# A change to a kernel

A Trainium2 kernel in raw Bass. Each change is traced through the code before it is run; then its result is given, and at the end why.

## The inputs

From the reference program:

~~~python
D_MODEL = 1024
BATCH = 1
SEQ = 1024
DEPTH = 2
DEC_BATCH = 8
DEC_SEQ = 16
PAST_LEN = 256
CHUNK = 64
N_EVEN = (DEPTH + 1) // 2
N_ODD = DEPTH // 2
EPS = 1e-6
F32 = jnp.float32
FOX_HEADS = 8
FOX_HEAD_DIM = 64
FOX_WIDTH = FOX_HEADS * FOX_HEAD_DIM
FOX_QBLOCK = 128
FOX_F_BIAS = 4.0
ML_HEADS = 4
ML_HEAD_DIM = 128
ML_WIDTH = ML_HEADS * ML_HEAD_DIM
ML_CONV = 4
ML_F_BIAS = 3.0
GLA_HEADS = 4
GLA_DK = 128
GLA_DV = 256
GLA_KW = GLA_HEADS * GLA_DK
GLA_VW = GLA_HEADS * GLA_DV
GLA_RANK = 16
GLA_TAU = 16.0
D_FF = 4 * D_MODEL
EVEN_SPLITS = (FOX_WIDTH, FOX_WIDTH, FOX_WIDTH, FOX_HEADS,
               2 * ML_WIDTH, ML_WIDTH, ML_WIDTH, ML_HEADS, ML_HEADS)
EVEN_IN = 3 * FOX_WIDTH + FOX_HEADS + 4 * ML_WIDTH + 2 * ML_HEADS
ODD_SPLITS = (GLA_KW, GLA_KW, GLA_VW, GLA_VW, GLA_RANK)
ODD_IN = 2 * GLA_KW + 2 * GLA_VW + GLA_RANK
kernel_name = "fox_mlstm_gla_streaming_step"
_drawn_inputs = setup_inputs
def setup_inputs(seed: int = 0) -> dict:
    key = jax.random.key(seed)
    ks = iter(jax.random.split(key, 32))
    def nrm(shape, scale=1.0):
        return jax.random.normal(next(ks), shape, F32) * scale
    D = D_MODEL
    return {
        "x_prompt": nrm((BATCH, SEQ, D)),
        "x_sample": nrm((DEC_BATCH, DEC_SEQ, D)),
        "cache_fox_k": nrm((N_EVEN, DEC_BATCH, PAST_LEN, FOX_HEADS, FOX_HEAD_DIM)),
        "cache_fox_v": nrm((N_EVEN, DEC_BATCH, PAST_LEN, FOX_HEADS, FOX_HEAD_DIM)),
        "cache_fox_logf": jax.nn.log_sigmoid(FOX_F_BIAS + nrm((N_EVEN, DEC_BATCH, PAST_LEN, FOX_HEADS))),
        "state_mlstm_c": nrm((N_EVEN, DEC_BATCH, ML_HEADS, ML_HEAD_DIM, ML_HEAD_DIM), 0.5),
        "state_mlstm_n": nrm((N_EVEN, DEC_BATCH, ML_HEADS, ML_HEAD_DIM), 0.5),
        "state_mlstm_m": nrm((N_EVEN, DEC_BATCH, ML_HEADS)),
        "state_mlstm_conv": nrm((N_EVEN, DEC_BATCH, ML_CONV - 1, 2 * ML_WIDTH)),
        "state_gla_s": nrm((N_ODD, DEC_BATCH, GLA_HEADS, GLA_DK, GLA_DV)),
        "norm_mix": 1.0 + nrm((DEPTH, D), 0.05),
        "norm_ffn": 1.0 + nrm((DEPTH, D), 0.05),
        "norm_final": 1.0 + nrm((D,), 0.05),
        "w_in_even": nrm((N_EVEN, D, EVEN_IN), D ** -0.5),
        "b_fox_f": FOX_F_BIAS + nrm((N_EVEN, FOX_HEADS), 0.5),
        "conv_w_ml": nrm((N_EVEN, ML_CONV, 2 * ML_WIDTH), ML_CONV ** -0.5),
        "conv_b_ml": nrm((N_EVEN, 2 * ML_WIDTH), 0.02),
        "b_ml_i": nrm((N_EVEN, ML_HEADS), 0.1),
        "b_ml_f": ML_F_BIAS + nrm((N_EVEN, ML_HEADS), 0.5),
        "g_ml": 1.0 + nrm((N_EVEN, ML_WIDTH), 0.05),
        "w_in_odd": nrm((N_ODD, D, ODD_IN), D ** -0.5),
        "w_gla_a2": nrm((N_ODD, GLA_RANK, GLA_KW), GLA_RANK ** -0.5),
        "b_gla_a": nrm((N_ODD, GLA_KW), 0.02),
        "g_gla": 1.0 + nrm((N_ODD, GLA_VW), 0.05),
        "w_out": nrm((DEPTH, D, D), D ** -0.5),
        "w_ff1": nrm((DEPTH, D, D_FF), D ** -0.5),
        "w_ff2": nrm((DEPTH, D_FF, D), D_FF ** -0.5),
    }
def setup_inputs(seed=0):
    import zlib
    import numpy as np
    out = dict(_drawn_inputs(seed))
    spreads = {}
    factors = {'cache_fox_logf': 2.783, 'b_gla_a': 5.824, 'g_gla': 3.23}
    for name, (base, spread) in spreads.items():
        noise = np.random.default_rng([zlib.crc32(name.encode()), seed]).standard_normal(out[name].shape)
        drawn = base * np.exp(spread * noise) if base else spread * noise
        out[name] = __import__('jax').numpy.asarray(drawn.astype(out[name].dtype))
    for name, factor in factors.items():
        out[name] = (out[name] * factor).astype(out[name].dtype)
    return out
~~~

## The kernel

This version passes the check below. Parts that the changes do not touch are left out, as marked.

~~~python
from contextlib import ExitStack
import numpy as np
import concourse.bass as bass
from concourse import mybir
F32 = mybir.dt.float32
F32R = mybir.dt.float32r
ALU = mybir.AluOpType
ACT = mybir.ActivationFunctionType
AX = mybir.AxisListType
P = 128
D = 1024
KC = D // P
SEQ, NSEQ, STEP, PAST = 1024, 8, 16, 256
T = SEQ + NSEQ * STEP
NT = T // P
PT = SEQ // P
GN = T // 3
FH, FD = 8, 64
MH, MD = 4, 128
# ... lines 20 to 22 left out
SLAB = 2048
# ... lines 24 to 36 left out
    same = (a // STEP) == (b // STEP)
# ... lines 38 to 48 left out
    sel = np.zeros((P, 8, P), np.float32)
# ... lines 50 to 68 left out
def streaming_step(nc, i, o, scratch, park_mo, park_mv, park_gv, park_cb):
    ctx = ExitStack()
    with ctx:
        def sb(name, shape):
            return ctx.enter_context(nc.sbuf_tensor(name, shape, F32))
        def sem(name):
            return ctx.enter_context(nc.semaphore(name))
# ... lines 76 to 85 left out
        lend = sb("lend", [P, 4 * SLAB])
        split = nc.alloc_sbuf_tensor_at("split", [P, 2, 2, SLAB], F32R, offset=at_split)
        masks = sb("masks", [P, C_N])
        sel = sb("sel", [P, 8, P])
        spare = sb("spare", [P, 2048])
        glrow = sb("glrow", [P, T])
# ... lines 92 to 96 left out
        ps = ctx.enter_context(nc.psum_tensor("ps", [P, 8, 512], F32))
# ... lines 98 to 102 left out
        def unit(k, n=4608, at=0):
            return span(k * UNIT + at, k * UNIT + at + n)
# ... lines 105 to 110 left out
        ident = mask(C_ID)
        convstate = few(KC * 27).rearrange("p (c n) -> p c n", c=KC)
# ... lines 113 to 121 left out
        pe_stage, act_stage, dve_stage, pool_stage = (sem(n) for n in ("pe_stage", "act_stage", "dve_stage", "pool_stage"))
# ... lines 123 to 127 left out
        gain_in = sem("gain_in")
        out_done = sem("out_done")
# ... lines 130 to 144 left out
            sem("s_" + n) for n in ("kt", "kts", "q", "s", "mx", "p", "pn", "pt", "pts", "o", "oev"))
        rows_in = [sem("rows_in0"), sem("rows_in1")]
# ... lines 147 to 154 stand in the diff
        norm_hi, mix_hi, mix_lo = sem("norm_hi"), sem("mix_hi"), sem("mix_lo")
        piece_out = [sem(f"piece_out{r}") for r in range(3)]
# ... lines 157 to 205 left out
        def enter(eng, stage):
            for s in (pe_stage, act_stage, dve_stage, pool_stage):
                eng.wait_ge(s, stage)
# ... lines 209 to 215 left out
        def tokens(k):
            return wide(k).rearrange("p (n d) -> p n d", n=NT)
# ... lines 218 to 224 left out
        MQ, MK, FK, FQ = fm(4), fm(5), fm(6), fm(7)
        FV, MO = tm(0, 512), fm(6)
        MV = unit(1, NT * MH * 129).rearrange("p (n h d) -> p n h d", n=NT, h=MH)
# ... lines 228 to 234 left out
        GQ, GKT, GG, GVT, CB = fm(6), fm(7), features(2), tokens(0), fm(4)
# ... lines 236 to 268 left out
        def scaled(dve, k, n):
# ... lines 270 to 274 left out
            dve.scalar_tensor_tensor(out=xs[:, n % 2], in0=x[:, n], scalar=rstd[:, n:n + 1], in1=gain_,
                                     op0=ALU.mult, op1=ALU.mult).then_inc(xs_ready, 1)
# ... lines 277 to 365 left out
        def as_groups(row):
            return row.rearrange("p (g t) -> p g t", g=3)
        def out_act(act, layer, sources, own):
            base = (OUT0, OUT1)[layer]
            if layer:
# ... lines 371 to 376 stand in the diff
                if n == 0:
                    hi_of(act, base + 1, free=True)
            for m in range(2, 5):
                hi_of(act, base + m)
            norm_tiles_act(act, 2 * layer + 1, own, w_add, 4 * NT * layer + 3 * NT)
# ... lines 382 to 388 stand in the diff
                pe.wait_ge(lo_ready, s + 1)
                for n in range(NT):
                    j = c * NT + n
                    if c == 0:
                        pe.wait_ge(mix_lo, NT * layer + n + 1)
# ... lines 394 to 404 stand in the diff
                    dve.wait_ge(x_in[j // 3], x_count(j // 3, 2, layer))
                xx = x[:, j % NT, (j // NT) * COLS:(j // NT + 1) * COLS]
                dve.tensor_tensor(xx, xx, ps[:, j % 4, 0:COLS], ALU.add).then_inc(w_add, 1)
            for n in range(NT):
                t = slice(n * P, (n + 1) * P)
                dve.wait_ge(mix_hi, NT * layer + n + 1)
                for c, src in enumerate(sources):
                    last = dve.tensor_tensor(part(4)[:, 4 * c:4 * c + 4, t], src[:, :, t],
                                             part(0)[:, 4 * c:4 * c + 4, t], ALU.subtract)
# ... lines 414 to 421 stand in the diff
        YBANK = (6, 7, 3, 4, 5, 0, 1, 2)
        YLAG = 4
        HTMP_ = (spare[:, 0:T], glrow[:, :])
# ... lines 425 to 506 left out
        def mlp_dve(dve, layer, x, hid):
            def body(blk, last):
                for j in range(HC):
                    tmp = HTMP_[j % 2]
                    dve.wait_ge(ff_relu, blk * HC + (layer * FF // P + j + 1))
                    dve.tensor_tensor(tmp, tmp, tmp, ALU.mult).then_inc(ff_sq, 1)
                    dve.wait_ge(ff_hi, blk * HC + (layer * FF // P + j + 1))
                    dve.tensor_tensor(hid[1][:, j], tmp, hid[0][:, j], ALU.subtract).then_inc(ff_lo, 1)
                def add(j, bank):
# ... lines 516 to 518 left out
                    dve.tensor_tensor(xx, xx, ps[:, bank, :], ALU.add).then_inc(ff_add, 1)
# ... lines 520 to 527 left out
            def final_tiles(add):
                for n in range(NT + 1):
# ... lines 530 to 539 left out
                    dve.scalar_tensor_tensor(out=unit(0, D, (m % 4) * D), in0=x[:, m], scalar=rstd[:, m:m + 1],
                                             in1=norm_parts(4)[2], op0=ALU.mult, op1=ALU.mult).then_inc(y_ready, 1)
# ... lines 542 to 554 left out
        SSQ, DEN, HSC = (few(NT * MH).rearrange("p (n h) -> p n h", n=NT) for _ in range(3))
# ... lines 556 to 569 left out
        def take(n):
            place[0] += n
            return span(place[0] - n, place[0])
# ... lines 573 to 576 left out
        QB = [take(640) for _ in range(2)]
        LOG_F = [take(384).rearrange("p (j r) -> p j r", j=3) for _ in range(2)]
        LNEW, SP, SPT_, PLF = take(128), take(384), take(384), take(128)
        SPT = SPT_.rearrange("p (j r) -> p j r", j=3)
        assert place[0] <= base2 + 2 * UNIT
        LATER = spare[:, 0:1152].rearrange("p (j k) -> p j k", j=3)
        place[0] = base2
        def take_heads(n):
            return [take(512).rearrange("p (h t) -> p h t", h=MH) for _ in range(n)]
# ... lines 586 to 600 stand in the diff
        place[0] = 5 * UNIT
        LA = take(512).rearrange("p (h t) -> p h t", h=GH)
        QE = take(512).rearrange("p (h t) -> p h t", h=GH)
        KS2 = [take(512).rearrange("p (h t) -> p h t", h=GH) for _ in range(2)]
        DIFF = [take(512).rearrange("p (h t) -> p h t", h=GH) for _ in range(4)]
        assert place[0] <= 6 * UNIT
        KST = glrow[:, 512:1024].rearrange("p (h t) -> p h t", h=GH)
        SS = spare[:, 0:1024].rearrange("p (h v) -> p h v", h=GH)
        OO = spare[:, 1024:2048].rearrange("p (h v) -> p h v", h=GH)
# ... lines 610 to 651 left out
        def _(sp):
            def place_of(n, chunk):
                return raw[:, n % 2, :].rearrange("p (k n) -> p k n", n=chunk)
            def load(n, src):
                if n >= 2:
                    sp.wait_ge(lo_ready, n - 1)
# ... lines 658 to 662 left out
                else:
                    sp.dma_start(place_of(n, COLS), src).then_inc(raw_in[n % 2], 16)
            def tokens_in(x):
                for g in range(3):
# ... lines 667 to 669 left out
                    if g == 0:
                        sp.wait_ge(param_in, 16 * 6)
                sp.dma_start(x[:, PT], i["x_sample"].rearrange("b t d -> (b t) d")).then_inc(x_in[2], 16)
            sp.dma_start(masks[:, :], i["c_masks"]).then_inc(const_in, 16)
            tokens_in(tokens(4))
            for n, src in enumerate(first_slabs):
                load(n, src)
                if n == GATES0 + 4:
                    for t in range(NT):
                        sp.wait_ge(fkT_taken, t + 1)
                        dst = o["p_fox_k"][0, 0, t * P:(t + 1) * P].rearrange("t h d -> t (h d)") if t < PT \
                            else o["s_fox_k"][0].rearrange("b t h d -> (b t) (h d)")
                        sp.dma_start(dst, FKST).then_inc(fk_out, 16)
                if n == OUT0 + 1:
                    for stage in (pe_stage, act_stage, dve_stage, pool_stage):
                        sp.wait_ge(stage, S_FOX)
                    for r in range(3):
                        sp.wait_ge(piece_out[r], 16 * 2 * NT // 3)
                    rows = o["p_fox_v"][0, 0].rearrange("(n p) h d -> p n (h d)", p=P)
# ... lines 689 to 694 stand in the diff
                    tokens_in(tokens(2))
            def mlp(layer, base):
                w1 = i["w_ff1"][layer].rearrange("(k p) (b n) -> b p k n", p=P, n=COLS)
                w2 = i["w_ff2"][layer].rearrange("(b k p) n -> b p k n", p=P, k=HC)
                with sp.Fori(0, BLOCKS) as blk:
                    for j, w in ((0, w1), (1, w1), (2, w2), (3, w2)):
                        n = base + j
                        sp.wait_ge(lo_ready, blk * 4 + (n - 1))
                        src = w[bass.ds(blk * 2 + j, 1)] if j < 2 else w[bass.ds(blk, 1), :, :, (j - 2) * 512:(j - 1) * 512]
                        src = src.rearrange("o p k n -> (o p) k n")
                        sp.dma_start(place_of(n, COLS if j < 2 else 512), src).then_inc(raw_in[n % 2], 16)
            mlp(0, MLP0)
            for n, src in enumerate(odd_slabs):
                load(ODD + n, src)
                if ODD + n == OUT1 + 1:
                    for stage in (pe_stage, act_stage, dve_stage, pool_stage):
                        sp.wait_ge(stage, S_GLA)
                    for g, (c0, c1) in enumerate(((0, P), (P, 3 * P), (3 * P, T))):
                        sp.dma_start(CB[:, :, c0:c1], park_cb[:, :, c0:c1]).then_inc(cb_back[g], 16)
                        sp.dma_start(GVT[:, 3 * g:3 * g + 3], park_gv[3 * g * P:(3 * g + 3) * P].rearrange("(n p) d -> p n d", p=P)
                                     ).then_inc(gv_back[g], 16)
                    for stage in (pe_stage, act_stage, dve_stage, pool_stage):
                        sp.wait_ge(stage, S_OUT1)
                    for g in range(3):
                        at = slice(3 * g * D, (3 * g + 3) * D)
                        sp.dma_start(wide(6)[:, at], scratch[:, at]).then_inc(x_in[g], 16)
            mlp(1, MLP1)
        @block.gpsimd
        def _(pool):
            outs, pown = [0], [0]
            def put(dst, src):
                outs[0] += 16
                pool.dma_start(dst, src).then_inc(out_done, 16)
            def gain(k):
                pool.dma_start(norm_parts(k)[2], norms[k][3].partition_broadcast(P)).then_inc(gain_in, 16)
# ... lines 730 to 780 left out
            def low_sums(h):
                row = head_rows(h)[1]
# ... lines 783 to 785 left out
                pool.tensor_tensor(k[1][row], FNROW[row], k[0][row], ALU.subtract).then_inc(f_qz, 1)
# ... lines 787 to 794 left out
            low_part(QP[0], FQ, 0).then_inc(f_qz, 1)
# ... lines 796 to 825 left out
            pool.memset(MV[:, :, :, 128:129], 1.0)
            for n in range(NT):
                pool.dma_start(MV[:, n, :, 0:128],
                               park_mv[n * P:(n + 1) * P].rearrange("p (h d) -> p h d", h=MH)).then_inc(back_in, 16)
            leave(pool, pool_stage)
# ... lines 831 to 840 stand in the diff
                    pool.wait_ge(m_o, n - 1)
                pool.tensor_tensor(QG[n % 2], MQ[:, :, n * P:(n + 1) * P], GB[n % 2], ALU.mult).then_inc(m_q, 1)
            def heads_scaled(n):
# ... lines 844 to 875 stand in the diff
            enter(pool, S_FF0)
            gain(2)
            mlp_pool(pool, 0, MLP0)
            leave(pool, pool_stage)
# ... lines 880 to 920 left out
            def state_factors(n):
                t = slice(n * P, (n + 1) * P)
                pool.wait_ge(l_eb, 2 * n + 1)
                pool.tensor_tensor(KS2[n % 2], KS2[n % 2], GKT[:, :, t], ALU.mult).then_inc(l_ks, 1)
                pool.wait_ge(l_eb, 2 * n + 2)
                pool.tensor_tensor(QE, QE, GQ[:, :, t], ALU.mult).then_inc(l_qe, 1)
# ... lines 927 to 953 left out
            pool.wait_ge(out_done, outs[0])
# ... lines 955 to 962 left out
            for n in range(NT):
                pool.wait_ge(y_ready, n + 1)
                dst = o["y_prompt"][0, n * P:(n + 1) * P] if n < PT else o["y_sample"].rearrange("b t d -> (b t) d")
                pool.dma_start(dst, unit(0, D, (n % 4) * D)).then_inc(slot_moved[n % 4], 16)
# ... lines 967 to 969 left out
        def _(pe):
            pe.wait_ge(const_in, 16)
            pe.wait_ge(param_in, 16 * 6)
            pe.transpose(ps[:, 0, 0:56], unit(0, P)[0:56, :], ident[0:56, 0:56]).then_inc(par_tr, 1)
# ... lines 974 to 1101 left out
            def seq_scores(b):
# ... lines 1103 to 1111 left out
                pe.matmul(out[:, 256:384], ident, mask(C_MW + 112 - STEP * b), start=False, stop=True).then_inc(s_s, 1)
# ... lines 1113 to 1125 left out
            def ml_inputs(n):
# ... lines 1127 to 1129 left out
                if n >= 4:
                    pe.wait_ge(h_mix, n - 3)
# ... lines 1132 to 1146 left out
                for h in range(MH):
                    last = pe.transpose(ps[:, 3, h * P:(h + 1) * P], MK[:, h, t], ident)
                last.then_inc(m_kt, 1)
# ... lines 1150 to 1156 stand in the diff
                ml_inputs(n + 1)
                if n >= 2:
                    pe.wait_ge(m_dm, n + 2)
                    heads_turn(n - 2, 0)
                pe.wait_ge(m_a, n + 1)
                pe.wait_ge(m_q, n + 1)
                pe.wait_ge(m_cn, n + 1)
                if n >= 1:
                    pe.wait_ge(m_num, n)
# ... lines 1166 to 1169 left out
                last.then_inc(m_o, 1)
                pe.wait_ge(m_kw, n + 1)
                for h in range(MH):
                    last = pe.matmul(ps[:, 6 + h // 2, (h % 2) * 129:(h % 2 + 1) * 129], KW[n % 2][:, h], MV[:, n, h],
                                     start=True, stop=True)
                last.then_inc(m_u, 1)
            pe.wait_ge(h_mix, PT - 2)
            heads_turn(PT - 2, 0)
            pe.wait_ge(m_cn, PT + 1)
            pe.wait_ge(m_a, PT + 1)
# ... lines 1180 to 1222 stand in the diff
            leave(pe, pe_stage)
            enter(pe, S_PROJ1)
# ... lines 1225 to 1335 left out
                    pe.matmul(state_bank(g), KEB[:, b], GVT[:, PT, h * GV:(h + 1) * GV],
                              start=True, stop=True).then_inc(l_u, 1)
# ... lines 1338 to 1344 stand in the diff
        @block.scalar
        def _(act):
            own = [0]
            rows = unit(0, P)
# ... lines 1349 to 1354 left out
            act.dma_start(unit(0, D, P)[0:24, :], i["state_mlstm_conv"][0].rearrange("b j f -> (b j) f")).then_inc(param_in, 16)
# ... lines 1356 to 1360 left out
            act.wait_ge(dve_stage, 1)
# ... lines 1362 to 1371 left out
            for j in range(20):
# ... lines 1373 to 1389 left out
                elif j < 12:
                    act.activation(as_groups(FQ[:, j - 8]), group(j), ACT.Copy, scale=FD ** -0.5).then_inc(fm_taken, 1)
# ... lines 1392 to 1442 left out
            def high_parts(h):
                r, row = head_rows(h)
# ... lines 1445 to 1447 left out
                act.activation(QP[h % 2][0][r], FQ[r, h // 2, 0:SEQ], ACT.Copy).then_inc(f_kh, 1)
            def high_sums(h):
                row = head_rows(h)[1]
                act.wait_ge(rows_in[h % 2], 16 * (h // 2 + 1))
                act.activation(KP[h % 2][0][row], FNROW[row], ACT.Copy).then_inc(f_nh, 1)
# ... lines 1453 to 1494 left out
            def ml_weights(n):
                act.wait_ge(m_gl, n + 1)
                if n >= 2:
                    act.wait_ge(m_cn, n)
                act.activation(GB[n % 2].rearrange("p h t -> p (h t)"), ps[:, 1, :], ACT.Exp).then_inc(m_g, 1)
# ... lines 1500 to 1503 left out
            def square(n, h):
                return act.activation(HJUNK[:, h], NUM[n % 2][:, h, 0:128], ACT.Square, accum_out=SSQ[:, n, h:h + 1])
            def ml_num(n):
                act.wait_ge(m_o, n + 1)
                if n >= 2:
                    act.wait_ge(h_hs, n - 1)
                act.activation(NUM[n % 2].rearrange("p (b h) d -> p b (h d)", b=2), ps[:, 4:6, 0:258], ACT.Copy).then_inc(m_num, 1)
                act.wait_ge(m_num, n + 1)
                for h in range(MH):
                    last = square(n, h)
                last.then_inc(m_sq, 1)
            def ml_root(n):
                act.wait_ge(h_mean, n + 1)
                link(act, act_own, own, act.activation(HSC[:, n], SSQ[:, n], ACT.Ln))
                act.activation(HSC[:, n], HSC[:, n], ACT.Exp, scale=-0.5).then_inc(h_root, 1)
# ... lines 1519 to 1527 left out
            act.wait_ge(c_ct, 1)
            act.activation(CN_OUT.rearrange("p h t -> p (h t)"), ps[:, 2, :], ACT.Copy)
            act.activation(NOUT[0:4, :], ps[0:4, 3, 0:P], ACT.Copy)
            act.activation(NCOL, ps[:, 3, P:P + 32], ACT.Copy)
# ... lines 1532 to 1555 stand in the diff
            enter(act, S_FF0)
            mlp_act(act, 0, MLP0, HID0, own)
            leave(act, act_stage)
# ... lines 1559 to 1584 left out
            for c in range(8):
# ... lines 1586 to 1590 left out
                act.activation(GG[:, c], GG[:, c], ACT.Copy, scale=g_gla[:, c:c + 1]).then_inc(fm_taken, 1)
# ... lines 1592 to 1602 left out
            def gla_exp_state(n):
# ... lines 1604 to 1611 left out
                else:
                    act.activation(ecl[:, n % 2], cb[:, :, STEP - 1:P:STEP], ACT.Exp).then_inc(l_eb, 1)
# ... lines 1614 to 1651 left out
        def _(dve):
            own = [0]
            def after(ins):
                link(dve, dve_own, own, ins)
# ... lines 1656 to 1772 left out
            def seq_queries(b):
# ... lines 1774 to 1783 left out
                dve.tensor_scalar(LP[:, 2], LNEW, mask(C_IND + b, 1), None, ALU.mult).then_inc(s_q, 1)
            def seq_max(b):
                dve.wait_ge(s_s, b + 1)
                after(dve.tensor_reduce(stat[:, 0:1], ps[:, 2 + b % 2, 0:384], AX.X, ALU.max))
                dve.tensor_scalar(stat[:, 1:2], stat[:, 0:1], -1.0, None, ALU.mult).then_inc(s_mx, 1)
# ... lines 1789 to 1791 left out
            for b in range(NSEQ):
                dve.wait_ge(s_p, b + 1)
                after(dve.reciprocal(stat[:, 3:4], stat[:, 2:3]))
                dve.tensor_scalar(SP, SP, stat[:, 3:4], None, ALU.mult).then_inc(s_pn, 1)
# ... lines 1796 to 1807 left out
            def ml_mask(n):
# ... lines 1809 to 1812 left out
                dve.tensor_tensor(WT, ps[:, 0, :].rearrange("p (h t) -> p h t", h=MH),
                                  mask(m).unsqueeze(1).broadcast_to([P, MH, P]), ALU.add).then_inc(m_dm, 1)
            def ml_products(n):
# ... lines 1816 to 1819 left out
                dve.tensor_tensor(AT[n % 2], WT, ps[:, 2, :].rearrange("p (h t) -> p h t", h=MH), ALU.mult).then_inc(m_a, 1)
                dve.wait_ge(m_kt, n + 1)
                if n == PT:
                    dve.tensor_copy(KW[n % 2].rearrange("p h t -> p (h t)"), ps[:, 3, :]).then_inc(m_kw, 1)
# ... lines 1824 to 1834 left out
            def ml_mean(n):
                dve.wait_ge(m_num, n + 1 if n < PT else PT + MH)
                den, d = NUM[n % 2][:, :, 128:129], DEN[:, n].unsqueeze(2)
                after(dve.scalar_tensor_tensor(out=d, in0=den, scalar=-1.0, in1=den, op0=ALU.mult, op1=ALU.max))
                after(dve.scalar_tensor_tensor(out=DEN[:, n], in0=enmT[:, n], scalar=1e18, in1=DEN[:, n], op0=ALU.min, op1=ALU.max))
                after(dve.scalar_tensor_tensor(out=DEN[:, n], in0=DEN[:, n], scalar=EPS, in1=DEN[:, n], op0=ALU.mult, op1=ALU.mult))
                dve.wait_ge(m_sq, n + 1)
                dve.scalar_tensor_tensor(out=SSQ[:, n], in0=SSQ[:, n], scalar=1.0 / MD, in1=DEN[:, n], op0=ALU.mult,
                                         op1=ALU.add).then_inc(h_mean, 1)
            def ml_mix(n, bank):
                dve.wait_ge(back_in, 16 * NT + 16)
                dve.wait_ge(h_tr, n + 1)
                for h in range(MH):
                    v = MO[:, h, n * P:(n + 1) * P]
                    last = dve.scalar_tensor_tensor(out=v, in0=ps[:, bank, h * P:(h + 1) * P], scalar=g_ml[:, h:h + 1], in1=v,
                                                    op0=ALU.mult, op1=ALU.mult)
                last.then_inc(h_mix, 1)
            ml_mask(0)
            ml_products(0)
            for n in range(PT):
                if n >= 1:
                    ml_state(n - 1).then_inc(m_cn, 1)
                ml_mask(n + 1)
                if n >= 1:
                    ml_mean(n - 1)
                ml_products(n + 1)
# ... lines 1861 to 1867 stand in the diff
            leave(dve, dve_stage)
# ... lines 1869 to 1897 stand in the diff
            leave(dve, dve_stage)
            enter(dve, S_PROJ1)
            dve.wait_ge(a_pre, 1)
            for m in range(4):
                dve.wait_ge(fm_taken, 20 + 5 + 2 * m + 1)
                dve.scalar_tensor_tensor(out=CTMP[:, m], in0=CB_[:, m], scalar=-1.0, in1=CB_[:, m], op0=ALU.mult,
                                         op1=ALU.min).then_inc(a_cb, 1)
                dve.wait_ge(a_e, m + 1)
                after(dve.scalar_tensor_tensor(out=CTMP[:, m], in0=CB_[:, m], scalar=0.0, in1=CTMP[:, m], op0=ALU.min,
                                               op1=ALU.subtract))
                after(dve.tensor_scalar(CTMP[:, m], CTMP[:, m], 1.0 / TAU, None, ALU.mult))
                dve.tensor_tensor_scan(CB_[:, m], RESET, CTMP[:, m], 0.0, ALU.mult, ALU.add).then_inc(a_scan, 1)
# ... lines 1910 to 1912 left out
            def gla_factors(n):
                t = slice(n * P, (n + 1) * P)
                for l in levels_of(n):
# ... lines 1916 to 1921 left out
                    dve.tensor_tensor(second, e_second, halves(GQ[:, :, t], w)[1], ALU.mult).then_inc(l_m, 1)
            def gla_choose(n, l):
# ... lines 1924 to 1926 left out
                dve.copy_predicated(LA, LEVEL_MASK[:, l].unsqueeze(1).broadcast_to([P, GH, P]), ring_bank(e)).then_inc(l_free, 1)
            def gla_state(n):
                dve.wait_ge(l_u, n + 1)
                for h in range(GH):
                    dve.scalar_tensor_tensor(out=SS[:, h], in0=SS[:, h], scalar=ecl[:, n % 2, h, 0:1], in1=half_banks(h),
                                             op0=ALU.mult, op1=ALU.add).then_inc(l_sn, 1)
            def gla_mix(n):
                for r in range(2):
# ... lines 1935 to 1937 left out
                    dve.tensor_tensor(v, v, ring_bank(e), ALU.mult).then_inc(l_free, 1)
# ... lines 1939 to 1960 left out
            for h in range(GH):
# ... lines 1962 to 1971 left out
                for b in range(NSEQ):
                    g = NSEQ * h + b
                    dve.wait_ge(l_u, PT + g + 1)
                    dve.scalar_tensor_tensor(out=SNEW[h % 2][:, b // 4, b % 4], in0=SIN[h % 2][:, b // 4, b % 4],
                                             scalar=ecl[:, PT % 2, h, b:b + 1], in1=state_bank(g),
                                             op0=ALU.mult, op1=ALU.add).then_inc(l_sn, 1)
# ... lines 1978 to 1984 stand in the diff
INPUTS = ["x_prompt", "x_sample", "cache_fox_k", "cache_fox_v", "cache_fox_logf", "state_mlstm_c", "state_mlstm_n",
# ... lines 1986 to 1988 left out
OUTPUTS = {
    "y_prompt": (1, SEQ, D), "y_sample": (NSEQ, STEP, D),
    "p_fox_k": (1, 1, SEQ, FH, FD), "p_fox_v": (1, 1, SEQ, FH, FD), "p_fox_logf": (1, 1, SEQ, FH),
    "p_mlstm_c": (1, 1, MH, MD, MD), "p_mlstm_n": (1, 1, MH, MD), "p_mlstm_m": (1, 1, MH),
    "p_mlstm_conv": (1, 1, 3, D), "p_gla_s": (1, 1, GH, GK, GV),
# ... lines 1994 to 2017 left out
~~~

## The check

Each version is built for the chip and then run in the instruction-level simulator with its race detector on. The run must end, and the outputs must be finite and agree with the reference within bounds. A version can fail by a data race, a semaphore race, a deadlock, NaN or inf, wrong values, a read of memory that it has not written, or a refusal by the build. The simulator fills memory that was never written with NaN and refuses most reads of bytes that still belong to an earlier tile. The race detector takes semaphore waits and drains, with what follows from them, as order. Queue order serves between TensorE's matmuls and transposes, except in the row-tile case below; on another engine it does not order a compute instruction's write after an earlier compute instruction's read, whatever the distance. It also counts as data races, when nothing orders them, two engines on one PSUM bank and 32-partition quadrant, reads included; two matmuls from different row tiles of one tiling mode into one bank and quadrant; and two Pool instructions in which different Q7 cores both read or both write the same 16 partitions, the cores being counted from each operand's start partition. A wait on an engine's compute instruction covers its earlier compute instructions. Most reads of SBUF or PSUM bytes last written under another tensor's name are refused, padding included.

## Change 1, to the kernel above

~~~diff
--- before.py
+++ after.py
@@ -147,8 +147,8 @@
         slot_moved = [sem(f"slot_moved{r}") for r in range(4)]
         m_b, m_gl, m_s, m_kt, m_dm, m_w, m_g, m_q, m_a, m_kw, m_o, m_num, m_sq, m_u, m_cn = (
             sem("m_" + n) for n in ("b", "gl", "s", "kt", "dm", "w", "g", "q", "a", "kw", "o", "num", "sq", "u", "cn"))
-        c_in, c_tr, c_ev, c_qg, c_kw, c_u, c_cn, c_ct, c_ctev, c_o, c_out = (
-            sem("c_" + n) for n in ("in", "tr", "ev", "qg", "kw", "u", "cn", "ct", "ctev", "o", "out"))
+        c_in, c_tr, c_ev, c_qg, c_kw, c_u, c_cn, c_ct, c_zero, c_o, c_out = (
+            sem("c_" + n) for n in ("in", "tr", "ev", "qg", "kw", "u", "cn", "ct", "zero", "o", "out"))
         h_mean, h_root, h_hs, h_tr, h_mix = (sem("h_" + n) for n in ("mean", "root", "hs", "tr", "mix"))
         w_y, w_add = sem("w_y"), sem("w_add")
         ff_h, ff_relu, ff_sq, ff_hi, ff_lo, ff_y, ff_add = (sem("ff_" + n) for n in ("h", "relu", "sq", "hi", "lo", "y", "add"))
@@ -371,6 +371,8 @@
                 hi_of(act, base, free=True)
             for n in range(NT):
                 t = slice(n * P, (n + 1) * P)
+                if n == PT and not layer:
+                    act.wait_ge(h_mix, NT)
                 for c, src in enumerate(sources):
                     last = act.activation(part(0)[:, 4 * c:4 * c + 4, t], src[:, :, t], ACT.Copy)
                 last.then_inc(mix_hi, 1)
@@ -382,7 +384,7 @@
         def out_pool(pool, layer):
             for m in range(0 if layer else 1, 5):
                 lo_of(pool, (OUT0, OUT1)[layer] + m)
-        def out_pe(pe, layer):
+        def out_pe(pe, layer, between):
             h = part(0), part(4)
             for c in range(4):
                 s = (OUT0, OUT1)[layer] + c
@@ -394,11 +396,13 @@
                     if j >= 4:
                         pe.wait_ge(w_add, 4 * NT * layer + j - 3)
                     proj_tm(pe, ps[:, j % 4, 0:COLS], s, h, n, n == 0).then_inc(w_y, 1)
+                    if j == 0:
+                        between()
                     if c == 3 and n >= 2:
                         tile_turn(pe, 2 * layer + 1, n - 2)
             tile_turn(pe, 2 * layer + 1, NT - 2)
             tile_turn(pe, 2 * layer + 1, NT - 1)
-        def out_dve(dve, layer, x, sources):
+        def out_dve(dve, layer, x, sources, between):
             def add(j):
                 dve.wait_ge(w_y, 4 * NT * layer + j + 1)
                 if j < NT and j % 3 == 0:
@@ -414,8 +418,12 @@
                 last.then_inc(mix_lo, 1)
                 if n >= 1:
                     add(n - 1)
+                if n == 2:
+                    between()
             for j in range(NT - 1, 3 * NT):
                 add(j)
+            if not layer:
+                dve.wait_ge(out_done, STATES_OUT)
             norm_tiles_dve(dve, 2 * layer + 1, lambda n: add(3 * NT + n))
         HC = HB // P
         YJ = 2 * NT
@@ -586,15 +594,19 @@
         (WT,), GB, AT, QG, KW = (take_heads(n) for n in (1, 2, 2, 2, 2))
         CN = take(MH * 129).rearrange("p (h d) -> p h d", h=MH)
         NUM = [take(MH * 129).rearrange("p (h d) -> p h d", h=MH) for _ in range(2)]
-        HST = take_heads(2)
-        CNS = take(NSEQ * 129).rearrange("p (b d) -> p b d", b=NSEQ)
-        NROW, NOUT = take(128), take(128)
-        NCOL, NNEW = take(32), take(36)
+        HST = (take_heads(2) * 5)[:PT] + [glrow[:, 0:512].rearrange("p (h t) -> p h t", h=MH)]
+        CNS = [take(NSEQ * 129), unit(5, NSEQ * 129, 2048)]
+        CNS = [row.rearrange("p (b d) -> p b d", b=NSEQ) for row in CNS]
+        NROW, NOUT, NB = take(128), take(128), take(512)
+        NCOL, NNEW, NGATE = take(32), take(4), take(40)
         assert place[0] <= base2 + 2 * UNIT
-        CRAW = [unit(0, 1024, 1024 * h).rearrange("p (b d) -> p b d", b=NSEQ) for h in range(MH)]
-        QGB = lend[:, T:T + NSEQ * 144]
-        KWB = lend[:, 2 * T:2 * T + 1024].rearrange("p (b d) -> p b d", b=NSEQ)
+        CRAW = [unit(0, 1024, 1024 * h) for h in range(2)] + [spare[:, 1024 * h:1024 * (h + 1)] for h in range(2)]
+        CRAW = [row.rearrange("p (b d) -> p b d", b=NSEQ) for row in CRAW]
+        QGB = [lend[:, T:T + NSEQ * 144], unit(4, NSEQ * 144, 1024)]
+        KWB = [unit(5, 1024, 1024 * r).rearrange("p (b d) -> p b d", b=NSEQ) for r in range(2)]
+        CONV_ROWS = unit(4, 1024)
         CN_OUT = AT[1 - PT % 2]
+        STATES_OUT = 16 * 11
         HJUNK = lend[:, 3328:3840].rearrange("p (h d) -> p h d", h=MH)
         EL = [lend[:, 3584 * r:3584 * (r + 1)].rearrange("p (l h t) -> p l h t", l=7, h=GH)
               for r in range(2)]
@@ -689,6 +701,12 @@
                     sp.dma_start(FV[:, 0:2], rows[:, 0:2]).then_inc(fv_in[0], 16)
                     sp.dma_start(FV[:, 2:PT], rows[:, 2:PT]).then_inc(fv_in[1], 16)
                     sp.dma_start(FV[:, PT], o["s_fox_v"][0].rearrange("b t h d -> (b t) (h d)")).then_inc(fv_in[1], 16)
+                    for stage in (pe_stage, act_stage, dve_stage, pool_stage):
+                        sp.wait_ge(stage, S_ML)
+                    sp.dma_start(NROW[0:32, :], i["state_mlstm_n"][0].rearrange("b h d -> (b h) d")).then_inc(c_in, 16)
+                    sp.dma_start(NB[0:NSEQ, :], i["state_mlstm_n"][0].rearrange("b h d -> b (h d)")).then_inc(c_in, 16)
+                    for h in range(MH):
+                        sp.dma_start(CRAW[h], i["state_mlstm_c"][0, :, h].rearrange("b e d -> e b d")).then_inc(c_in, 16)
                 if n == OUT0 + 2:
                     for stage in (pe_stage, act_stage, dve_stage, pool_stage):
                         sp.wait_ge(stage, S_OUT0)
@@ -831,10 +849,6 @@
             enter(pool, S_ML)
             pool.dma_start(fm(6), park_mo).then_inc(back_in, 16)
             pool.memset(CN.rearrange("p h d -> p (h d)"), 0.0).then_inc(m_cn, 1)
-            pool.memset(QGB, 0.0)
-            pool.dma_start(NROW[0:32, :], i["state_mlstm_n"][0].rearrange("b h d -> (b h) d")).then_inc(c_in, 16)
-            for h in range(MH):
-                pool.dma_start(CRAW[h], i["state_mlstm_c"][0, :, h].rearrange("b e d -> e b d")).then_inc(c_in, 16)
             def gated_queries(n):
                 pool.wait_ge(m_g, n + 1)
                 if n >= 2:
@@ -844,32 +858,39 @@
                 pool.wait_ge(h_root, n + 1)
                 if n >= 2:
                     pool.wait_ge(h_tr, n - 1)
-                pool.tensor_tensor(HST[n % 2], NUM[n % 2][:, :, 0:128], HSC[:, n].unsqueeze(2).broadcast_to([P, MH, MD]),
+                pool.tensor_tensor(HST[n], NUM[n % 2][:, :, 0:128], HSC[:, n].unsqueeze(2).broadcast_to([P, MH, MD]),
                                    ALU.mult).then_inc(h_hs, 1)
             gated_queries(0)
             for n in range(PT):
                 gated_queries(n + 1)
+                if n == 0:
+                    pool.memset(QGB[0], 0.0).then_inc(c_zero, 1)
                 if n >= 1:
                     heads_scaled(n - 1)
             heads_scaled(PT - 1)
             leave(pool, pool_stage)
             enter(pool, S_MLS)
+            pool.memset(QGB[1], 0.0).then_inc(c_zero, 1)
             put(o["p_mlstm_c"][0, 0].rearrange("h e d -> e h d"), CN_OUT)
             put(o["p_mlstm_n"][0, 0], NOUT[0:4, :])
+            pool.wait_ge(c_o, 1)
+            put(o["p_mlstm_conv"][0, 0], CONV_ROWS[0:3, :])
+            put(o["s_mlstm_conv"][0].rearrange("b j f -> (b j) f"), CONV_ROWS[3:27, :])
             lo_of(pool, OUT0)
-            for h in range(MH):
-                pool.wait_ge(c_ctev, h + 1)
-                pool.dma_start(o["s_mlstm_c"][0, :, h].rearrange("b e d -> e b d"), CRAW[h]).then_inc(c_out, 16)
+            def state_to(h):
+                pool.wait_ge(c_cn, h + 1)
+                return o["s_mlstm_c"][0, :, h].rearrange("b e d -> e b d")
+            for h in range(2):
+                pool.dma_start(state_to(h), CRAW[h]).then_inc(c_out, 16)
+                if h == 0:
+                    put(o["s_mlstm_n"][0].rearrange("b h d -> b (h d)"), NB[0:NSEQ, :])
+            pool.wait_ge(c_out, 16 * 2)
+            pool.wait_ge(out_done, outs[0])
+            put(state_to(2), CRAW[2])
             heads_scaled(PT)
-            pool.wait_ge(c_o, 1)
-            put(o["s_mlstm_n"][0].rearrange("b h d -> (b h) d"), NROW[0:32, :])
-            cs = KWB.rearrange("p b d -> p (b d)")
-            put(o["p_mlstm_conv"][0, 0], cs[0:3, :])
-            put(o["s_mlstm_conv"][0].rearrange("b j f -> (b j) f"), cs[3:27, :])
-            pool.wait_ge(c_out, 16 * MH)
-            pool.wait_ge(out_done, outs[0])
             leave(pool, pool_stage)
             enter(pool, S_OUT0)
+            put(state_to(3), CRAW[3])
             gain(1)
             out_pool(pool, 0)
             leave(pool, pool_stage)
@@ -1150,7 +1171,7 @@
             def heads_turn(n, bank):
                 pe.wait_ge(h_hs, n + 1)
                 for h in range(MH):
-                    last = pe.transpose(ps[:, bank, h * P:(h + 1) * P], HST[n % 2][:, h], ident)
+                    last = pe.transpose(ps[:, bank, h * P:(h + 1) * P], HST[n][:, h], ident)
                 last.then_inc(h_tr, 1)
             ml_inputs(0)
             for n in range(PT):
@@ -1180,43 +1201,53 @@
             for h in range(MH):
                 last = pe.transpose(ps[:, 2, h * P:(h + 1) * P], CN[:, h, 0:128], ident)
             pe.wait_ge(m_kw, PT + 1)
-            pe.wait_ge(c_in, 16 * MH + 16)
-            pe.transpose(ps[0:4, 3, 0:P], NNEW[:, 32:36], ident)
+            pe.wait_ge(c_in, 16 * MH + 32)
+            pe.transpose(ps[0:4, 3, 0:P], NNEW, ident)
             pe.transpose(ps[:, 3, P:P + 32], NROW[0:32, :], ident[0:32, 0:32]).then_inc(c_ct, 1)
             pe.wait_ge(m_g, PT + 1)
             heads_turn(PT - 1, 1)
             leave(pe, pe_stage)
             enter(pe, S_MLS)
-            pe.wait_ge(c_in, 16 * MH + 16)
-            for h in range(MH):
+            def states_turn(h):
                 for b in range(NSEQ):
                     last = pe.transpose(ps[:, b // 4, (b % 4) * P:(b % 4 + 1) * P], CRAW[h][:, b], ident)
                 last.then_inc(c_tr, 1)
+            pe.wait_ge(c_in, 16 * MH + 32)
+            states_turn(0)
+            for c in range(KC):
+                last = pe.transpose(ps[0:27, 6 + c // 4, (c % 4) * P:(c % 4 + 1) * P], convstate[:, c], ident)
+            last.then_inc(c_ct, 1)
+            for h in range(MH):
+                last = pe.matmul(ps[0:NSEQ, 3, h * P:(h + 1) * P], WT[:, h, STEP - 1:P:STEP], KW[PT % 2][:, h],
+                                 start=True, stop=True)
+            last.then_inc(c_ct, 1)
+            for h in range(MH):
                 pe.wait_ge(c_ev, h + 1)
+                if h + 1 < MH:
+                    states_turn(h + 1)
                 pe.wait_ge(c_qg, h + 1)
-                out = ps[:, 4, 0:129]
+                if h == 1:
+                    pe.wait_ge(c_cn, 1)
+                if h >= 2:
+                    pe.wait_ge(m_num, PT + h - 1)
+                out = ps[:, 2 + h % 2, 0:129]
                 pe.matmul(out, AT[PT % 2][:, h], MV[:, PT, h], start=True, stop=False)
                 for b in range(NSEQ):
-                    last = pe.matmul(out, QGB[:, b * P:(b + 1) * P], CNS[:, b], start=False, stop=(b == NSEQ - 1))
+                    last = pe.matmul(out, QGB[h % 2][:, b * P:(b + 1) * P], CNS[h % 2][:, b], start=False, stop=(b == NSEQ - 1))
                 last.then_inc(m_o, 1)
                 pe.wait_ge(c_kw, h + 1)
-                for b in range(NSEQ):
-                    last = pe.matmul(ps[:, 5 + b // 3, (b % 3) * 129:(b % 3 + 1) * 129], KWB[:, b], MV[:, PT, h],
-                                     start=True, stop=True)
+                if h == 1:
+                    pe.wait_ge(c_o, 1)
+                if h >= 2:
+                    pe.wait_ge(c_cn, h)
+                for c in range(2):
+                    last = pe.matmul(ps[:, 4 + 2 * (h % 2) + c, :], MV[:, PT, h, 0:128],
+                                     KWB[h % 2][:, 4 * c:4 * c + 4].rearrange("p b d -> p (b d)"), start=True, stop=True)
                 last.then_inc(c_u, 1)
-                pe.wait_ge(c_cn, h + 1)
-                for b in range(NSEQ):
-                    last = pe.transpose(ps[:, b // 4, (b % 4) * P:(b % 4 + 1) * P], CNS[:, b, 0:128], ident)
-                last.then_inc(c_ct, 1)
-                pe.wait_ge(c_ctev, h + 1)
-            pe.transpose(ps[0:32, 2, 0:P], NNEW[:, 0:32], ident)
-            for c in range(KC):
-                last = pe.transpose(ps[0:27, 5 + c // 4, (c % 4) * P:(c % 4 + 1) * P], convstate[:, c], ident)
-            last.then_inc(c_ct, 1)
-            heads_turn(PT, 3)
             leave(pe, pe_stage)
             enter(pe, S_OUT0)
-            out_pe(pe, 0)
+            enter(pe, S_OUT0)
+            out_pe(pe, 0, lambda: heads_turn(PT, 4))
             leave(pe, pe_stage)
             enter(pe, S_FF0)
             mlp_pe(pe, 0, MLP0, (part(0), part(4)), HID0)
@@ -1338,7 +1369,7 @@
             gla_turn(PT)
             leave(pe, pe_stage)
             enter(pe, S_OUT1)
-            out_pe(pe, 1)
+            out_pe(pe, 1, lambda: None)
             leave(pe, pe_stage)
             enter(pe, S_FF1)
             mlp_pe(pe, 1, MLP1, (part(0), part(4)), HID1)
@@ -1532,24 +1563,31 @@
             ml_root(PT - 1)
             leave(act, act_stage)
             enter(act, S_MLS)
+            def states_in(h):
+                act.wait_ge(c_tr, h + 1)
+                if h >= 2:
+                    act.wait_ge(m_o, PT + h - 1)
+                act.activation(CNS[h % 2][:, :, 0:128], ps[:, 0:2, :].rearrange("p b (s d) -> p (b s) d", s=4), ACT.Copy)
+                act.activation(CNS[h % 2][:, :, 128:129], NCOL.rearrange("p (b h) -> p b h", h=MH)[:, :, h:h + 1],
+                               ACT.Copy).then_inc(c_ev, 1)
+            def sample_num(h):
+                act.wait_ge(m_o, PT + h + 1)
+                act.activation(NUM[PT % 2][:, h], ps[:, 2 + h % 2, 0:129], ACT.Copy).then_inc(m_num, 1)
+                act.wait_ge(m_num, PT + h + 1)
+                return square(PT, h)
+            states_in(0)
+            states_in(1)
+            act.wait_ge(c_ct, 2)
+            act.activation(CONV_ROWS[0:27, :].rearrange("p (a f) -> p a f", a=2), ps[0:27, 6:8, :], ACT.Copy).then_inc(c_o, 1)
             hi_of(act, OUT0, free=True)
             for h in range(MH):
-                act.wait_ge(c_tr, h + 1)
-                act.activation(CNS[:, :, 0:128], ps[:, 0:2, :].rearrange("p b (s d) -> p (b s) d", s=4), ACT.Copy)
-                act.activation(CNS[:, :, 128:129], NCOL.rearrange("p (b h) -> p b h", h=MH)[:, :, h:h + 1], ACT.Copy).then_inc(c_ev, 1)
-                act.wait_ge(m_o, PT + h + 1)
-                act.activation(NUM[PT % 2][:, h], ps[:, 4, 0:129], ACT.Copy).then_inc(m_num, 1)
-                act.wait_ge(m_num, PT + h + 1)
-                last = square(PT, h)
-                if h == MH - 1:
-                    last.then_inc(m_sq, 1)
-                act.wait_ge(c_ct, h + 2)
-                act.activation(CRAW[h].rearrange("p (a b) d -> p a (b d)", a=2), ps[:, 0:2, :], ACT.Copy).then_inc(c_ctev, 1)
-            act.wait_ge(c_ct, MH + 2)
-            act.activation(NROW[0:32, :], ps[0:32, 2, 0:P], ACT.Copy)
-            act.activation(KWB.rearrange("p (a b) d -> p a (b d)", a=2)[0:27], ps[0:27, 5:7, :], ACT.Copy).then_inc(c_o, 1)
+                last = sample_num(h)
+                if h + 2 < MH:
+                    states_in(h + 2)
+            last.then_inc(m_sq, 1)
             ml_root(PT)
             leave(act, act_stage)
+            enter(act, S_OUT0)
             enter(act, S_OUT0)
             out_act(act, 0, (FQ, MO), own)
             leave(act, act_stage)
@@ -1861,7 +1899,7 @@
                 if n >= 2:
                     ml_mix(n - 2, 0)
             after(ml_state(PT - 1))
-            dve.tensor_copy(NNEW[:, 32:36].unsqueeze(2), CN[:, :, 128:129]).then_inc(m_cn, 1)
+            dve.tensor_copy(NNEW.unsqueeze(2), CN[:, :, 128:129]).then_inc(m_cn, 1)
             ml_mix(PT - 2, 0)
             ml_mean(PT - 1)
             ml_mix(PT - 1, 1)
@@ -1869,29 +1907,48 @@
             enter(dve, S_MLS)
             dve.wait_ge(m_kw, PT + 1)
             dve.wait_ge(m_q, PT + 1)
-            for h in range(MH):
-                if h >= 1:
-                    dve.wait_ge(m_o, PT + h)
-                    dve.wait_ge(c_u, h)
-                dve.tensor_copy(QGB.rearrange("p (b x) -> p b x", x=144)[:, :, 0:STEP],
+            def sample_inputs(h):
+                dve.wait_ge(c_zero, min(h + 1, 2))
+                if h >= 2:
+                    dve.wait_ge(m_o, PT + h - 1)
+                dve.tensor_copy(QGB[h % 2].rearrange("p (b x) -> p b x", x=144)[:, :, 0:STEP],
                                 QG[PT % 2][:, h].rearrange("p (b t) -> p b t", b=NSEQ)).then_inc(c_qg, 1)
+                if h >= 2:
+                    dve.wait_ge(c_u, h - 1)
                 for b in range(NSEQ):
                     e = b * STEP + STEP - 1
-                    last = dve.tensor_scalar(KWB[:, b], KW[PT % 2][:, h], WT[:, h, e:e + 1], None, ALU.mult)
+                    last = dve.tensor_scalar(KWB[h % 2][:, b], KW[PT % 2][:, h], WT[:, h, e:e + 1], None, ALU.mult)
                 last.then_inc(c_kw, 1)
+            def sample_state(h):
                 dve.wait_ge(c_u, h + 1)
                 for b in range(NSEQ):
                     e = b * STEP + STEP - 1
-                    last = dve.scalar_tensor_tensor(out=CNS[:, b], in0=CNS[:, b], scalar=GB[PT % 2][:, h, e:e + 1],
-                                                    in1=ps[:, 5 + b // 3, (b % 3) * 129:(b % 3 + 1) * 129],
+                    last = dve.scalar_tensor_tensor(out=CRAW[h][:, b], in0=CRAW[h][:, b], scalar=GB[PT % 2][:, h, e:e + 1],
+                                                    in1=ps[:, 4 + 2 * (h % 2) + b // 4, (b % 4) * P:(b % 4 + 1) * P],
                                                     op0=ALU.mult, op1=ALU.add)
-                after(last)
-                dve.tensor_copy(NNEW[:, 0:32].rearrange("p (b h) -> p b h", h=MH)[:, :, h:h + 1], CNS[:, :, 128:129]).then_inc(c_cn, 1)
-            ml_mean(PT)
-            ml_mix(PT, 3)
+                last.then_inc(c_cn, 1)
+            sample_inputs(0)
+            gates = NGATE[0:NSEQ, 0:32].rearrange("p (h b) -> p h b", h=MH)
+            after(dve.tensor_tensor(gates, GB[PT % 2][0:NSEQ, :, STEP - 1:P:STEP],
+                                    ident[0:NSEQ, 0:NSEQ].unsqueeze(1).broadcast_to([NSEQ, MH, NSEQ]), ALU.mult))
+            after(dve.tensor_reduce(NGATE[0:NSEQ, 32:36], gates, AX.X, ALU.add))
+            dve.wait_ge(c_ct, 3)
+            dve.wait_ge(c_in, 16 * MH + 32)
+            for h in range(MH):
+                d = slice(h * P, (h + 1) * P)
+                dve.scalar_tensor_tensor(out=NB[0:NSEQ, d], in0=NB[0:NSEQ, d], scalar=NGATE[0:NSEQ, 32 + h:33 + h],
+                                         in1=ps[0:NSEQ, 3, d], op0=ALU.mult, op1=ALU.add)
+            sample_inputs(1)
+            for h in range(MH):
+                if h == MH - 1:
+                    ml_mean(PT)
+                sample_state(h)
+                if h + 2 < MH:
+                    sample_inputs(h + 2)
             leave(dve, dve_stage)
             enter(dve, S_OUT0)
-            out_dve(dve, 0, tokens(2), (FQ, MO))
+            enter(dve, S_OUT0)
+            out_dve(dve, 0, tokens(2), (FQ, MO), lambda: ml_mix(PT, 4))
             leave(dve, dve_stage)
             enter(dve, S_FF0)
             mlp_dve(dve, 0, tokens(2), HID0)
@@ -1978,7 +2035,7 @@
             gla_mix(PT)
             leave(dve, dve_stage)
             enter(dve, S_OUT1)
-            out_dve(dve, 1, tokens(6), (GG[:, 0:4], GG[:, 4:8]))
+            out_dve(dve, 1, tokens(6), (GG[:, 0:4], GG[:, 4:8]), lambda: None)
             leave(dve, dve_stage)
             enter(dve, S_FF1)
             mlp_dve(dve, 1, tokens(6), HID1)
~~~

### Trace

1. Hunks in order.
 - Semaphores: c_ctev becomes c_zero.
 - out_act: layer 0 waits h_mix ≥ NT at n == PT.
 - out_pe and out_dve take `between`. Layer 0 DVE waits out_done ≥ STATES_OUT before its norm tiles.
 - Buffers: HST has nine entries, the last in glrow. CNS, QGB and KWB are doubled, partly in units 4 and 5. CRAW[2..3] move to spare. NB and NGATE are new and NNEW shrinks.
 - SP: six c_in loads after S_ML.
 - Pool: c_zero memsets, conv puts, state puts from CRAW, and the last put in S_OUT0.
 - PE, S_MLS: states_turn to banks 0-1, conv to 6-7, the n update to 3, numerators to 2/3, and updates to 4-5/6-7. heads_turn(PT) moves to bank 4 in S_OUT0.
 - ACT: states_in, sample_num and the early conv copy. DVE: sample_inputs, the NB update and sample_state in CRAW.

2. Does the region at base2 still fit? WT, GB, AT, QG and KW take 9·512 = 4608 words. CN makes 5124, NUM 6156, two HST slots 7180, CNS[0] 8212. NROW+NOUT+NB (768) gives 8980, and 32+4+40 gives 9056. Two units hold at least 9216, from the default n=4608, so at least 160 words (640 bytes) remain. The assertion holds. `(take_heads(2) * 5)[:PT]` gives eight alternating entries and the glrow slice is HST[8].

3. Do the new regions overlap? Unit 4 holds CONV_ROWS 0..1024 and QGB[1] 1024..2176. Unit 5 holds KWB 0..2048 and CNS[1] 2048..3080. All are disjoint. These units are MQ and MK, whose shown readers (gated_queries, ml_inputs) are in S_ML; the new writers come after `enter(..., S_MLS)`. Unit 0 now has only CRAW[0..1]. Spare 0..2048 holds CRAW[2..3].

4. Loads: SP reaches them after load(OUT0+1), which needs only lo_ready ≥ OUT0, then waits S_ML from all stages. Nothing in S_ML waits on a later SP load in the shown lines. Six DMAs give 96, and both consumers wait `16 * MH + 32` = 96, the full sum, so no partial count is trusted. FV in unit 0 was consumed in the fox stages. Whether a left-out S_ML line uses spare cannot be seen.

5. PE, h=0. After c_in, states_turn(0) fills banks 0-1 (c_tr 1); conv fills 6-7 (c_ct 2, after the one from S_ML); the n matmuls fill bank 3 (c_ct 3). ACT's states_in(0) gives c_ev 1, PE writes states_turn(1), and ACT's states_in(1) gives c_ev 2, then c_o 1 after reading 6-7. QGB[0] has c_zero 1, so c_qg 1 arrives; bank 2 is written (m_o PT+1), and banks 4-5 after c_kw 1 (c_u 1).

6. h=1: c_ev 2, states_turn(2), c_qg 2 (DVE has passed c_ct 3 and c_zero 2). Can bank 3 be overwritten while DVE reads the n update? `pe.wait_ge(c_cn, 1)` comes from sample_state(0), behind the NB instructions in DVE order, so it covers them. Banks 6-7 wait `c_o`, which closes the conv read.

7. h=2 and h=3. Banks 2 and 3 wait m_num PT+1 and PT+2, the copies out of those same banks. Banks 4-5 at h=2 wait c_cn 2, and 6-7 at h=3 wait c_cn 3, both beyond the needed readers. ACT rewrites CNS[0] after m_o PT+1 and CNS[1] after PT+2. QGB reuse has the same m_o waits; KWB reuse has c_u 1 and 2. CRAW[h] is rewritten only after c_u h+1, and PE transposed it earlier in its stream.

8. Can the early ml_mean(PT) lock DVE? It needs m_num PT+4, hence m_o PT+4, hence c_qg 4. sample_inputs(3) runs after sample_state(1), before the h=3 trip. PE's other needs there are c_ev 4 from states_in(3), issued after sample_num(1), and m_num PT+2. The m_o increment precedes any need for c_cn 3. m_sq follows sample_num(3). No cycle closes.

9. Arithmetic. CRAW is [e, b, d]; its transpose serves the query. The old update was KWB.T @ MV on [d, e]; the new one is MV[...,0:128].T @ KWB, giving [e, (b d)], four sequences of 128 columns per bank, matching `b // 4` and `b % 4`. GB multiplies MQ at every partition, so it is a row broadcast over partitions and stays a valid scalar. For n, WT columns 15, 31..127 give [8,128] per head. The identity product picks GB at column 16b+15 on partition b, and the reduce is [8,4,8] to [8,4]. `after` orders both before NGATE is read as a scalar, which meets the DVE warning in the Trainium skill's "VectorE: DVE Perf Modes". Column 128 of CNS still carries old n for the denominator.

10. Operands: each matmul output stays in one bank (128, 129 or 512 fp32). DVE stt has one PSUM input. Pool touches only SBUF. The SBUF pairs all start at partition 0. QGB's 1152 words cover stride 144, and slice b·128 puts the block at column 16b.

11. Output DMAs. CRAW[0..1] go on c_out and Pool waits the full 32. NB, CN_OUT, NOUT and CONV_ROWS are covered by the full out_done wait before `leave`, so the token load into units 2-3 and the writes of part(0) and part(4) are safe. CRAW[2] and CRAW[3] stay in flight into S_OUT0. Is 16·11 the right total? Seven puts are shown from S_MLS on: p_c, p_n, two conv, s_n, state 2, state 3. Four must come earlier. Fox k and v outputs are tied to fk_out and piece_out, leaving p/s logf and p/s mlstm_m, plausibly four; those lines are left out. ACT's norm waits on w_add past 3·NT, whose adds follow DVE's wait, so ACT is held too. Where gain(1) lands is not shown.

12. S_OUT0: PE j=0 uses bank 0, then heads_turn(PT, 4) reads glrow, outside the reloaded region. h_hs PT+1 comes from Pool in S_MLS. DVE at n=2 adds j=1 and then runs ml_mix(PT, 4), waiting h_tr PT+1. PE has already passed j=0. h_mix reaches 9, ACT then copies tile 8, and mix_hi 9 lets DVE read MO there; that also orders DVE's own write before its read. Output banks are 0-3, clear of 4; a later tile_turn follows w_add counts issued after the mix. The doubled `enter` calls repeat satisfied waits.

13. HST[8] overwrites glrow 0..512 only in S_MLS, after the S_ML stages. Its Pool write and PE read share h_hs. HTMP's use of glrow begins in S_FF0. No shown reader remains in between.

14. No fault was met. The riskiest new access is the late CRAW[2..3] traffic in spare. `dve.wait_ge(out_done, STATES_OUT)` closes it if the four earlier puts are as the output list suggests; a wrong total would give a hang, a semaphore race or a data race. Next is hidden use of spare in S_ML. The forecast is a pass.

Verdict before the run: it passes the check (chance of passing: 80 in 100).

### Result

The version passed the check.

## Why change 1 passed

A near version failed with a data race:

~~~text
RaceCondition: Single-core race (core 0)
WRITE(sel) without proper synchronization with prior op WRITE(sel) that updates gain_in to 32, but this WRITE only waited on gain_in >= 16. Both are SDMA packets (numbered per (queue, engine) ring, over the whole run, in the order their producers registered them): prior is packets on SWDGE queue 0 (qPoolDynamic) engines 0,1,2,3,4,5,6,7,8,9,10,11,12,13,14,15 (#96 on engine 0); current is packets on SWDGE queue 0 (qPoolDynamic) engines 0,1,2,3,4,5,6,7,8,9,10,11,12,13,14,15 (#97 on engine 0): same ring (engine 0), but no packet from #96 up to (not including) #97 carries DMB or WB, and a bit on th [cut]
[cut]
~~~

From that version to this one:

~~~diff
--- before.py
+++ after.py
@@ -595,5 +595,5 @@
         CN = take(MH * 129).rearrange("p (h d) -> p h d", h=MH)
         NUM = [take(MH * 129).rearrange("p (h d) -> p h d", h=MH) for _ in range(2)]
-        HST = take_heads(2)
+        HST = (take_heads(2) * 5)[:PT] + [glrow[:, 0:512].rearrange("p (h t) -> p h t", h=MH)]
         CNS = [take(NSEQ * 129), unit(5, NSEQ * 129, 2048)]
         CNS = [row.rearrange("p (b d) -> p b d", b=NSEQ) for row in CNS]
@@ -859,5 +859,5 @@
                 if n >= 2:
                     pool.wait_ge(h_tr, n - 1)
-                pool.tensor_tensor(HST[n % 2], NUM[n % 2][:, :, 0:128], HSC[:, n].unsqueeze(2).broadcast_to([P, MH, MD]),
+                pool.tensor_tensor(HST[n], NUM[n % 2][:, :, 0:128], HSC[:, n].unsqueeze(2).broadcast_to([P, MH, MD]),
                                    ALU.mult).then_inc(h_hs, 1)
             gated_queries(0)
@@ -892,6 +892,4 @@
             enter(pool, S_OUT0)
             put(state_to(3), CRAW[3])
-            gain(1)
-            enter(pool, S_OUT0)
             gain(1)
             out_pool(pool, 0)
@@ -1174,5 +1172,5 @@
                 pe.wait_ge(h_hs, n + 1)
                 for h in range(MH):
-                    last = pe.transpose(ps[:, bank, h * P:(h + 1) * P], HST[n % 2][:, h], ident)
+                    last = pe.transpose(ps[:, bank, h * P:(h + 1) * P], HST[n][:, h], ident)
                 last.then_inc(h_tr, 1)
             ml_inputs(0)
~~~

The near version issues `gain(1)` twice, with only a second `enter(pool, S_OUT0)` between. Each call is a DMA into `norm_parts(1)[2]`, which the message places in `sel`. The message says the prior write takes `gain_in` to 32 while the later one had waited only for 16. The repeated `enter` reads four stage semaphores already satisfied, so it cannot cover the first DMA. The rule comes from the message, and the DMA page agrees: two DMA writes to the same bytes on one queue are not ordered by the queue, and a wait for the first one's full completion count orders them. In this version `put(state_to(3), CRAW[3])` is followed by one `gain(1)`, so the second writer is gone. The doubled `enter` on PE, ACT and DVE issues no write.

The other place it could break is tile PT of the heads. `heads_scaled(PT)` runs in S_MLS, but `heads_turn(PT, 4)` now reads in S_OUT0, after SP may be loading `tokens(2)`. The two taken slots lie in the `base2` area, likely those two units. `HST[n]` sends tile PT to `glrow[:, 0:512]`, outside it. The near version kept `HST[n % 2]`; its printed message does not reach that hazard, so it is not run.

On a chip. No chip run of this version is shown, and a pass in the simulator leaves that open.

The trace in hindsight. The forecast was right. Step 12 decided it for the state area: it puts tile PT in glrow, "outside the reloaded region", and treats the doubled `enter` calls as harmless. Recounted: 9056 words of at least 9216, 96 for `c_in`, and seven puts from S_MLS on, which leaves four of the 11. Step 11 guessed those four ("plausibly four") and left open "Where gain(1) lands"; the message puts it in `sel`. The trace did not count `gain(1)` calls. The pass settles that the total of 11 and the hidden uses of spare raised no fault in the simulator. Steps 4, 11 and 14 rested partly on left-out lines.

To carry over. When work moves across a stage boundary, count each DMA issue that lands in the new stage and check that a rewrite of the same buffer is ordered after the earlier DMA's completion, as by a wait for its full semaphore count. Check too that any buffer read after the boundary lies outside what the new stage reloads, or that a wait orders the read before the reload.
